# A change to a kernel

A Trainium2 kernel in Tile for eight cores. Each change is traced through the code before it is run; then its result is given, and at the end why.

## The inputs

From the reference program:

~~~python
D_MODEL = 2048
BATCH = 1
SEQ = 256
DEPTH = 2
N_MIXERS = 2
EPS = 1e-6
CONV_WIDTH = 4
SSD_EXPAND = 2
SSD_D_INNER = SSD_EXPAND * D_MODEL
SSD_HEAD_DIM = 64
SSD_HEADS = SSD_D_INNER // SSD_HEAD_DIM
SSD_GROUPS = 8
SSD_HEADS_PER_GROUP = SSD_HEADS // SSD_GROUPS
SSD_D_STATE = 128
SSD_CHUNK = 128
SSD_BC_WIDTH = SSD_GROUPS * SSD_D_STATE
SSD_CONV_DIM = SSD_D_INNER + 2 * SSD_BC_WIDTH
SSD_PROJ = SSD_D_INNER + SSD_CONV_DIM + SSD_HEADS
ML_D_INNER = 2 * D_MODEL
ML_HEADS = 8
ML_V_DIM = ML_D_INNER // ML_HEADS
ML_QK_DIM = ML_V_DIM // 2
ML_QK_WIDTH = 2 * ML_HEADS * ML_QK_DIM
ML_CHUNK = 64
ML_PROJ = ML_QK_WIDTH + 3 * ML_D_INNER + 2 * ML_HEADS
N_SSD = (DEPTH + 1) // 2
N_ML = DEPTH // 2
kernel_name = "hybrid_ssd_mlstm_adaln_trunk"
F32 = jnp.float32
~~~

The reference program's inputs, by name, type and shape, before any split over the cores:

~~~text
x: bfloat16 [1, 256, 2048]
c: bfloat16 [1, 2048]
norm_w: bfloat16 [2, 2048]
ada_w: bfloat16 [2, 2048, 6144]
ada_b: bfloat16 [2, 6144]
ssd_w_in: bfloat16 [1, 2048, 10304]
ssd_conv_w: bfloat16 [1, 4, 6144]
ssd_conv_b: bfloat16 [1, 6144]
ssd_dt_bias: bfloat16 [1, 64]
ssd_a_log: bfloat16 [1, 64]
ssd_d: bfloat16 [1, 64]
ssd_norm_w: bfloat16 [1, 4096]
ssd_w_out: bfloat16 [1, 4096, 2048]
ml_w_in: bfloat16 [1, 2048, 16400]
ml_conv_w: bfloat16 [1, 4, 4096]
ml_conv_b: bfloat16 [1, 4096]
ml_igate_b: bfloat16 [1, 8]
ml_fgate_b: bfloat16 [1, 8]
ml_norm_w: bfloat16 [1, 4096]
ml_w_out: bfloat16 [1, 4096, 2048]
final_norm_w: bfloat16 [2048]
~~~

## The kernel

This version passes the check below. Parts that the changes do not touch are left out, as marked.

~~~python
from concourse import mybir
import concourse.bass as bass
BF = mybir.dt.bfloat16
F32 = mybir.dt.float32
AF = mybir.ActivationFunctionType
ALU = mybir.AluOpType
AX = mybir.AxisListType
ALL = ("core_a", "core_b", "hbm")
GROUPS = [list(range(8))]
EPS = 1e-6
def input_shard_spec():
    return {
        "ssd_w_out": (None, ALL, None),
        "ml_w_out": (None, ALL, None),
        "ssd_norm_w": (None, ALL),
        "ml_norm_w": (None, ALL),
        "ssd_dt_bias": (None, ALL),
        "ssd_a_log": (None, ALL),
        "ssd_d": (None, ALL),
        "ml_igate_b": (None, ALL),
        "ml_fgate_b": (None, ALL),
    }
def kernel(tc, ins, outs):
    nc = tc.nc
    pe, act, dve, pool, sp = nc.tensor, nc.scalar, nc.vector, nc.gpsimd, nc.sync
# ... lines 26 to 32 left out
    with stack:
# ... lines 34 to 39 left out
        def acc_t():
            return psA.tile([128, 4, 128], F32, name="acc")
        def mm_t():
            return psM.tile([128, 512], F32, name="mm")
        def sm_t():
            return psS.tile([128, 512], F32, name="sm")
        def wchunk():
            return wp.tile([128, 16, 256], BF, name="wch")
        def t_(shape, dt, name, tag=None):
            return cst.tile(shape, dt, name=name, tag=tag or name)
        def tt(out, a, b, op):
            return dve.tensor_tensor(out=out, in0=a, in1=b, op=op)
        def sts(out, a, s, op0, b, op1):
            return dve.scalar_tensor_tensor(out=out, in0=a, scalar=s, in1=b, op0=op0, op1=op1)
        ET = mybir.EngineType
# ... lines 55 to 59 left out
        onesb = t_([128, 128], BF, "onesb")
        dve.memset(onesb[:], 1.0)
        onesf = t_([128, 128], F32, "onesf")
# ... lines 63 to 94 left out
        def ada_bias(l):
            act.dma_start(out=rowsE[0:6, :],
                          in_=ab[l, :, ds(apid * 256, 256)].rearrange("s (j f) -> s j f", f=128))
        tiny = t_([1, 2], F32, "tiny")
        def preload(f):
            act.activation(tiny[0:1, 0:1], nhalf[0:1, 0:1], f)
# ... lines 101 to 106 left out
        sp.dma_start(out=xt[0][:], in_=xv[:, 0, :])
        ada = [ins["ada_w"][l].rearrange("(k p) c -> p k c", p=128) for l in range(2)]
        lds = []
        def load_ada(l, s, parts=4):
            w = wchunk()
            n = 16 // parts
            for h in range(parts):
                lds.append(sp.dma_start(out=w[:, n * h:n * h + n, :],
                                        in_=ada[l][:, n * h:n * h + n, ds(pid * 256 + s * 2048, 256)]))
            return w
        w_sc0 = load_ada(0, 1)
        w_sh0 = load_ada(0, 0)
        sp.dma_start(out=xt[1][:], in_=xv[:, 1, :])
# ... lines 120 to 125 left out
        def dep(inst, on, sync, reason):
            nm = lambda x: getattr(x, "ins", x)
            tc.add_manual_dep(nm(inst), nm(on).name, mybir.DependencyInfo(
                mybir.DependencyClass.Sync if sync else mybir.DependencyClass.NoSync, mybir.DependencyReason.DATA), reason=reason)
        Wi = ins["ssd_w_in"][0].rearrange("(k p) c -> p k c", p=128)
        Wm = ins["ml_w_in"][0].rearrange("(k p) c -> p k c", p=128)
        def load_cols(W, off, stride):
            w = wchunk()
            for h in range(4):
                lds.append(sp.dma_start(out=w[:, 4 * h:4 * h + 4, :], in_=W[:, 4 * h:4 * h + 4, ds(pid * stride + off, 256)]))
            return w
# ... lines 137 to 139 left out
        sp.dma_start(out=w_dt[:], in_=Wi[:, :, ds(pid * 8 + 10240, 8)])
        w_x.append(load_cols(Wi, 4096 + 256, 512))
        ident = t_([128, 128], BF, "ident")
        dve.tensor_copy(ident[:], identf[:])
        def gemv(ps, off, w):
            for j in range(2):
                for k in range(16):
                    o = 2 * (off + j)
                    pe.matmul(ps[:, o:o + 2], w[:, k, j * 128:(j + 1) * 128], c2[:, k, :], start=(k == 0), stop=(k == 15))
        def exchange(dst, src, stream, **kw):
            with tc.collective(replica_groups=GROUPS, shared_outs=[dst], sems=1, stream=stream) as cc:
                inc = cc.remote_dma_broadcast_einops(dst, src, remote_sem=cc.sems[0], **kw)
                cc.wait_inc(cc.sems[0], inc, acquire=[dst])
                return cc.last_trigger
        def fold2(out, ps, n, bias):
            v = ps[:, 0:2 * n].rearrange("p (c two) -> p c two", two=2)
            tt(out, v[:, :, 0], bias, ALU.add)
            tt(out, out, v[:, :, 1], ALU.add)
# ... lines 158 to 163 left out
        def colscale(out, col, n=128):
            dg = t_([n, n], F32, "dg%d" % n if n < 128 else "dg")
            dve.tensor_scalar(out=dg[0:n, 0:n], in0=identf[0:n, 0:n], scalar1=col, scalar2=None, op0=ALU.mult)
            pe.matmul(out, onesf[0:n, :], dg[0:n, 0:n], start=True, stop=True)
        def x_square(h):
            junk = t_([128, 2048], BF, "junk", ("eAA", "eAB")[h])
            act.activation(junk[:], xt[h][:], AF.Square, accum_out=ssx[:, h:h + 1])
        def x_rstd(h):
            dve.tensor_scalar(out=ssx[:, h:h + 1], in0=ssx[:, h:h + 1], scalar1=1.0 / 2048, scalar2=EPS, op0=ALU.mult, op1=ALU.add)
            powx.append(pool.tensor_tensor(out=rx[:, h:h + 1], in0=ssx[:, h:h + 1], in1=nhalf[:], op=ALU.pow))
        def x_bc_mm(h):
            ps = sm_t()
            colscale(ps[:, 0:128], rx[:, h:h + 1])
            return ps
        def x_bcast(h):
            ps = x_bc_mm(h)
            dve.tensor_copy(rbs[h][:], ps[:, 0:128])
        def x_tr(h, kk, eng=None):
            ev = x_tr_mm(h, kk)
            ev(eng)
# ... lines 184 to 190 left out
            def ev(eng):
                if eng is act:
                    act.copy(o, v)
                else:
                    dve.tensor_copy(o, v)
            return ev
        def x_norm(h, kks=range(4)):
            for kk in kks:
                tt(xnT[h][kk // 2][:, 4 * (kk % 2):4 * (kk % 2) + 4, :], xTr[:, 4 * kk:4 * kk + 4, 128 * h:128 * h + 128],
                   rbs[h][:].unsqueeze(1).to_broadcast([128, 4, 128]), ALU.mult)
        def warm_up(n, mm=False):
            warm = mm_t()[:].rearrange("p (a b) -> p a b", a=4) if mm else psY.tile([128, 4, 128], F32, name="yps")
            for _ in range(n):
                pe.matmul(warm if mm else warm[:], ident[:], negm[:].unsqueeze(1).to_broadcast([128, 4, 128]), start=True, stop=True)
# ... lines 205 to 210 left out
        ps = sm_t()
# ... lines 212 to 224 left out
        ps = sm_t()
# ... lines 226 to 249 left out
        def prs_make():
            ps = sm_t()
            pe.matmul(ps[:, 0:32], rows[0:64, :], ident[0:64, 16:48], start=True, stop=True)
            pe.matmul(ps[:, 32:40], onesb[0:1, :], brow[0:1, 16:24], start=True, stop=True)
            for i in range(2):
                pe.matmul(ps[0:8, 40 + i:41 + i], brow[0:1, 8 * i:8 * i + 8], onesb[0:1, 0:1], start=True, stop=True)
            dve.tensor_copy(prsT[:], ps[:, 0:32])
            dve.tensor_copy(hb[:], ps[:, 32:40])
            dve.tensor_copy(hcol[:], ps[0:8, 40:42])
        def dg_build(js, eng):
            return [eng.tensor_scalar(out=dgx[:, j, k, :], in0=ident[:], scalar1=prs[:, 4 * k + j:4 * k + j + 1], scalar2=None, op0=ALU.mult)
                    for j in js for k in range(4)]
# ... lines 262 to 267 left out
        def load_wout(name):
            Wo = ins[name][0].rearrange("(k p) d -> p k d", p=128)
            res = []
            for i in range(2):
                w = wp.tile([128, 4, 1024], BF, name="wch")
                for h in range(4):
                    lds.append(sp.dma_start(out=w[:, h, :], in_=Wo[:, h, 1024 * i:1024 * i + 1024]))
                res.append(w)
            return res
# ... lines 277 to 282 left out
        sp.dma_start(out=wgr[:], in_=Wm[:, :, 16384:16400])
        ig = len(lds)
        w_og = [load_cols(Wm, 8192 + 256 * i, 512) for i in range(2)]
# ... lines 286 to 289 left out
        w_o2 = load_wout("ml_w_out")
        w_g1 = load_ada(1, 2)
        fnr = t_([8, 256], BF, "fnr")
        sp.dma_start(out=fnr[:], in_=ins["final_norm_w"].rearrange("(b f) -> b f", f=256))
        Acol = t_([8, 1], F32, "Acol")
        DI = t_([128, 8, 128], BF, "DI")
        def di_make():
            for h in range(8):
                dve.tensor_scalar(out=DI[:, h, :], in0=ident[:], scalar1=hb[:, h:h + 1], scalar2=None, op0=ALU.mult)
# ... lines 299 to 316 left out
        HE = [dve, dve, pool, dve, dve, dve, pool, dve, act, dve, dve, pool, dve, act, dve, act]
# ... lines 318 to 322 left out
        def dt_mm():
            psd = sm_t()
            psc = psd[:, 256:258]
            for k in range(16):
                pe.matmul(psd[0:40, 0:256], aWb[:, k, :], xTr[:, k, :], start=(k == 0), stop=(k == 15))
            for k in range(16):
                pe.matmul(psc[0:8, 0:2], w_dt[:, k, :], sh2[:, k, :], start=(k == 0), stop=(k == 15))
            return psd, psc
# ... lines 331 to 338 left out
        na3 = t_([72, 256], BF, "na3", "xb")
        def proj(w, h_of, mid=None):
            ps = acc_t()
            for j in range(2):
                for k in range(16):
                    pe.matmul(ps[:, j, :], w[:, k, 128 * j:128 * j + 128], h_of(k), start=(k == 0), stop=(k == 15))
                if mid is not None and j == 0:
                    mid()
            return ps[:, 0:2, :]
        def h1(h):
            return lambda k: hT[h][:, k, :]
# ... lines 350 to 356 left out
        BLK = {"AA": (0, 0), "AB": (0, 1), "BB": (1, 1)}
        def dt_rest(psd, psc):
            act.copy(dlo[:], psd[32:40, 0:256])
            tt(dtc[:], psc[0:8, 0:1], hcol[:, 0:1], ALU.add)
            tt(dtc[:], psc[0:8, 1:2], dtc[:], ALU.add)
            tt(dlo[:], psd[0:8, 0:256], dlo[:], ALU.add)
            for t in range(2):
                tt(dlo[:, 128 * t:128 * t + 128], dlo[:, 128 * t:128 * t + 128], rbs[t][0:8, :], ALU.mult)
            act.activation(dtr[:], dlo[:], AF.Softplus, bias=dtc[:])
            preload(AF.Exp)
        def av_make():
            dve.tensor_scalar(out=avr[:], in0=dtr[:], scalar1=Acol[:], scalar2=-1.0, op0=ALU.mult, op1=ALU.mult)
            dve.tensor_tensor_scan(out=acs[:], data0=ones8[:], data1=avr[:], initial=0.0, op0=ALU.mult, op1=ALU.add)
            dve.tensor_copy(a3[0:8, :], acs[:])
            tt(ares[:, 0, :], acs[:], a3[0:8, :], ALU.subtract)
            dve.tensor_copy(amid[:], ares[:, 0, :])
            dve.tensor_copy(a3[32:40, :], ares[:, 0, :])
            tt(ares[:, 1, :], ares[:, 0, :], amid[:], ALU.subtract)
            dve.tensor_copy(a3[64:72, :], ares[:, 1, :])
            dve.tensor_scalar(out=na3[:], in0=a3[:], scalar1=-1.0, scalar2=None, op0=ALU.mult)
        def dts_make():
            ps = sm_t()
            for t in range(2):
                pe.matmul(ps[:, 8 * t:8 * t + 8], dtr[:, 128 * t:128 * t + 128], identf[0:8, 0:8], start=True, stop=True)
            dve.tensor_copy(dts[:], ps[:, 0:16].rearrange("p (t h) -> p t h", t=2))
        def e_blk(nm):
            sb, tb = BLK[nm]
            E_ = t_([128, 8, 128], F32, "E" + nm, "e" + nm)
            for q in range(2):
                ps = mm_t()
                v = ps[:].rearrange("p (a b) -> p a b", a=4)
                pe.matmul(v, na3[:, 128 * sb:128 * sb + 128], i3[:, 4 * q:4 * q + 4].unsqueeze(2).to_broadcast([72, 4, 128]),
                          start=True, stop=False, skip_group_check=True)
                for i in range(4):
                    h = 4 * q + i
                    pe.matmul(v[:, i, :], i3[:, h:h + 1].to_broadcast([72, 128]), a3[:, 128 * tb:128 * tb + 128],
                              start=False, stop=(i == 3 and sb != tb), skip_group_check=True)
                if sb == tb:
                    pe.matmul(v, ident[:], negm[:].unsqueeze(1).to_broadcast([128, 4, 128]),
                              start=False, stop=True, skip_group_check=True)
                act.activation(E_[:, 4 * q:4 * q + 4, :], v, AF.Exp)
            Ed[nm] = E_
        def xres_make():
            ps = mm_t()
            for k in range(16):
                pe.matmul(ps[:, 32 * k:32 * k + 32], xo[:, 128 * k:128 * k + 128], ident[0:32, 0:32], start=True, stop=True)
            act.copy(xres[:].rearrange("p a b -> p (a b)"), ps[:])
        def rms_col(pcol, extra=None):
            col = t_([128, 1], F32, "rcol")
            if extra is None:
                dve.tensor_scalar(out=col[:], in0=pcol, scalar1=1.0 / 512, scalar2=EPS, op0=ALU.mult, op1=ALU.add)
            else:
                sts(col[:], pcol, 1.0 / 512, ALU.mult, extra, ALU.add)
            pool.tensor_tensor(out=col[:], in0=col[:], in1=nhalf[:], op=ALU.pow)
            return col
        def conv(out, src, t0, w, b, n=128):
            dve.tensor_scalar(out=out[0], in0=src[0][:, t0:t0 + n], scalar1=w[0][0], scalar2=b[0], op0=ALU.mult, op1=ALU.add)
            dve.tensor_scalar(out=out[1], in0=src[1][:, t0:t0 + n], scalar1=w[1][0], scalar2=b[1], op0=ALU.mult, op1=ALU.add)
            for k in range(1, 4):
                for i in range(2):
                    sts(out[i], src[i][:, t0 + k:t0 + k + n], w[i][k], ALU.mult, out[i], ALU.add)
        def s_x(i, h, mid=None):
            ps = proj(w_x[i], h1(h), mid)
            act.copy(xpre[:, 2 * i:2 * i + 2, 3 + 128 * h:131 + 128 * h], ps)
        def s_xconv(h):
            t0 = 128 * h
            pc = mm_t()
            pe.matmul(pc[:], onesb[0:1, :], brow[0:1, 24:536], start=True, stop=False, skip_group_check=True)
            for j in range(4):
                for k in range(4):
                    pe.matmul(pc[:, 128 * j:128 * j + 128], xpre[:, j, t0 + k:t0 + k + 128], dgx[:, j, k, :],
                              start=False, stop=(j == 3 and k == 3), skip_group_check=True)
            act.activation(xs[:, h, :], pc[:], AF.Silu)
        def s_xdt(h):
            tt(xdt[:, h, :].rearrange("p (h c) -> p h c", h=8), xs[:, h, :].rearrange("p (h c) -> p h c", h=8),
               dts[:, h, :].unsqueeze(2).to_broadcast([128, 8, 64]), ALU.mult)
        def s_bc(h):
            t0 = 128 * h
            ps = proj(w_bc, h1(h))
            act.copy(xpre[:, 4:6, 3 + t0:131 + t0], ps)
        def s_bcconv():
            cv = t_([128, 2, 256], F32, "cvbc", "cvq")
            conv([cv[:, b, :] for b in range(2)], [xpre[:, 4 + b] for b in range(2)], 0,
                 [[prs[:, 16 + 4 * b + k:17 + 4 * b + k] for k in range(4)] for b in range(2)], [prs[:, 24 + b:25 + b] for b in range(2)], 256)
            act.activation(bc[:], cv[:], AF.Silu)
        def s_cb(h, only=None):
            t0 = 128 * h
            for nm in ([only] if only else ["AA"] if h == 0 else ["AB", "BB"]):
                sb = BLK[nm][0]
                pc = mm_t()
                pe.matmul(pc[:, 0:128], bc[:, 0, 128 * sb:128 * sb + 128], bc[:, 1, t0:t0 + 128], start=True, stop=True)
                cb = t_([128, 128], F32, "cb" + nm)
                dve.tensor_copy(cb[:], pc[:, 0:128])
                M = t_([128, 8, 128], BF, "M" + nm)
                for q in range(2):
                    tt(M[:, 4 * q:4 * q + 4, :], Ed[nm][:, 4 * q:4 * q + 4, :], cb[:].unsqueeze(1).to_broadcast([128, 4, 128]), ALU.mult)
                Md[nm] = M
        st = {}
        def s_y(h):
            yps = psY.tile([128, 4, 128], F32, name="yps")
            st["y"] = yps
            for j in range(4):
                for hh in range(2):
                    hd = 2 * j + hh
                    o = yps[64 * hh:64 * hh + 64, j, :]
                    c = slice(64 * hd, 64 * hd + 64)
                    pe.matmul(o, xs[:, h, c], DI[:, hd, :], start=True, stop=False, skip_group_check=True)
                    if h == 0:
                        pe.matmul(o, xdt[:, 0, c], Md["AA"][:, hd, :], start=False, stop=True, skip_group_check=True)
                    else:
                        pe.matmul(o, xdt[:, 0, c], Md["AB"][:, hd, :], start=False, stop=False, skip_group_check=True)
                        pe.matmul(o, xdt[:, 1, c], Md["BB"][:, hd, :], start=False, stop=True, skip_group_check=True)
        def s_z(i, h):
            if i == 0:
                st["sz%d" % h] = t_([128, 4, 128], F32, "sz%d" % h, ("sz", "n10")[h])
            act.activation(st["sz%d" % h][:, 2 * i:2 * i + 2, :], proj(w_z[i], h1(h)), AF.Silu)
        def s_gate(i, h):
            if i == 0:
                st["sq"] = t_([128, 4, 128], BF, "sq")
                st["pss"] = sm_t()
            sz, sq, pss, yps = st["sz%d" % h], st["sq"], st["pss"], st["y"]
            s = slice(2 * i, 2 * i + 2)
            tt(sz[:, s, :], yps[:, s, :], sz[:, s, :], ALU.mult)
            act.activation(sq[:, s, :], sz[:, s, :], AF.Square)
            tt(gTs[h][:, s, :], sz[:, s, :], prs[:, 26 + 2 * i:28 + 2 * i].unsqueeze(2).to_broadcast([128, 2, 128]), ALU.mult)
        def s_ss(i):
            for j in range(2 * i, 2 * i + 2):
                pe.matmul(st["pss"][:, 0:1], st["sq"][:, j, :], onesb[:, 0:1], start=(j == 0), stop=(j == 3))
        def fscale(extra=None):
            return fscale2(rms_col(st["pss"][:, 0:1], extra))
        def fscale2(col):
            dg = t_([128, 128], F32, "dg")
            dve.tensor_scalar(out=dg[:], in0=identf[:], scalar1=col[:], scalar2=None, op0=ALU.mult)
            return dg
        def fbcast(fb, dg):
            pb = sm_t()
            pe.matmul(pb[:, 0:128], onesf[:], dg[:], start=True, stop=True)
            dve.tensor_copy(fb[:], pb[:, 0:128])
        obfs = {}
        def o_mm(w_o, y, kk):
            ps = acc_t()
            for k2 in range(4):
                k = 4 * kk + k2
                w = w_o[k // 8]
                c = (k % 8) * 128
                for j in range(4):
                    pe.matmul(ps[:, k2, :], w[:, j, c:c + 128], y[:, j, :], start=(j == 0), stop=(j == 3))
            return ps
        def o_ev(ps, fb, kk):
            if kk == 0:
                st["obf"] = t_([128, 8, 16, 16], BF, "obf", "n00")
            tt(st["obf"][:, :, 4 * kk:4 * kk + 4, :].rearrange("p s k t -> p k s t"),
               ps[:].rearrange("p k (s t) -> p k s t", s=8),
               fb[:].rearrange("p (s t) -> p s t", s=8).unsqueeze(1).to_broadcast([128, 4, 8, 16]), ALU.mult)
        def o_send(tag):
            rcv = t_([128, 8, 256], BF, "rcv", "n01")
            st["trig"] = exchange(rcv[:], st["obf"][:].rearrange("p s k t -> p s (k t)"), tag, rearrange="R p S f -> S p R f")
            return rcv
        def g_ev(ps, kk):
            if kk == 0:
                st["obf"] = t_([128, 2, 8, 8, 16], BF, "obf", "n00")
                st["rcv"] = t_([128, 2, 8, 128], BF, "rcv", "n01")
            r = 2 * kk
            tt(st["obf"][:, kk // 2, :, 4 * (kk % 2):4 * (kk % 2) + 4, :].rearrange("p s k t -> p k s t"),
               ps[:].rearrange("p k (s t) -> p k s t", s=8),
               M2[:, r:r + 2, :].rearrange("p r j -> p (r j)").unsqueeze(2).unsqueeze(3).to_broadcast([128, 4, 8, 16]), ALU.mult)
        def exchange2(pairs, stream, **kw):
            with tc.collective(replica_groups=GROUPS, shared_outs=[d for d, _ in pairs], sems=2, stream=stream) as cc:
                incs = []
                for i, (d, src) in enumerate(pairs):
                    incs.append(cc.remote_dma_broadcast_einops(d, src, remote_sem=cc.sems[i], **kw))
                for i, (d, src) in enumerate(pairs):
                    cc.wait_inc(cc.sems[i], incs[i], acquire=[d])
                return cc.last_trigger
        def g_send(tag):
            st["trig"] = exchange2([(st["rcv"][:, i], st["obf"][:, i].rearrange("p s k t -> p s (k t)")) for i in range(2)],
                                   tag, rearrange="R p S f -> S p R f")
        def g_sum0(h):
            ps = mm_t()
            for i in range(2):
                pe.matmul(ps[:, 0:256], ident[:], x1s[h][:, i].rearrange("p k t -> p (k t)"), start=(i == 0), stop=False, skip_group_check=True)
            return ps
        def g_sum(ps, rcv, i):
            for r in range(8):
                pe.matmul(ps[:, 128 * i:128 * i + 128], ident[:], rcv[:, i, r, :], start=False, stop=(r == 7), skip_group_check=True)
        def o_sum(rcv, tag, on_pe):
            if not on_pe:
                sm = t_([128, 256], F32, "psum_" + tag, "rsum")
                dve.tensor_reduce(out=sm[:], in_=rcv[:].rearrange("p r f -> p f r"), axis=AX.X, op=ALU.add)
                return sm[:]
            ps = mm_t()
            for r in range(8):
                pe.matmul(ps[:, 0:256], ident[:], rcv[:, r, :], start=(r == 0), stop=(r == 7))
            return ps[:, 0:256]
        mg = t_([128, 2], F32, "mg")
        MG = t_([128, 8, 2], F32, "MG")
# ... lines 553 to 559 left out
        def v4(ap):
            return ap.rearrange("p (r j) t -> p r j t", r=8)
        def v3(ap):
            return ap.rearrange("p a b -> p (a b)")
        def mf(M):
            return M.unsqueeze(3).to_broadcast([128, 8, 2, 16])
        def prm2_make():
            ps = sm_t()
            pe.matmul(ps[:, 0:32], rows2[:], ident[0:64, 0:32], start=True, stop=True)
            p2 = t_([128, 32], F32, "prm2")
            dve.tensor_copy(p2[:], ps[:, 0:32])
            return p2
        def mod_gate0():
            ps = sm_t()
            gemv(ps, 0, w_a1[0])
            fold2(mg[:], ps, 2, prm[:, 4:6])
            exchange(MG[:], mg[:], "mg", repeat="R p f -> S p R f")
        def mod_1(i):
            if i == 0:
                st["pm"] = sm_t()
            gemv(st["pm"], 2 * i, w_a1[1 + i])
            if i == 1:
                fold2(m1[:], st["pm"], 4, prm2[:, 0:4])
                sts(m1[:, 2:4], m1[:, 2:4], 1.0, ALU.add, prm[:, 8:10], ALU.mult)
                dep(lds[ig], exchange(M1[:], m1[:], "m1", repeat="R p f -> S p R f"), True, "loads behind the exchange")
        def b_x1(h, P1):
            X = x1[h]
            tt(v4(X[:]), P1.rearrange("p (r j t) -> p r j t", r=8, j=2), mf(MG[:]), ALU.mult)
            tt(X[:], X[:], xres[:, :, 16 * h:16 * h + 16], ALU.add)
            sqo = t_([128, 16, 16], BF, "sqo")
            act.activation(sqo[:], X[:], AF.Square)
            st["sqo"] = sqo
        def b_ss():
            pss = sm_t()
            for k in range(16):
                pe.matmul(pss[0:16, 0:1], st["sqo"][:, k, :], onesb[:, 0:1], start=(k == 0), stop=(k == 15))
            col = t_([16, 1], F32, "col16")
            dve.tensor_scalar(out=col[:], in0=pss[0:16, 0:1], scalar1=1.0 / 2048, scalar2=EPS, op0=ALU.mult, op1=ALU.add)
            pool.tensor_tensor(out=col[:], in0=col[:], in1=nhalf[0:16, :], op=ALU.pow)
            st["col"] = col
        def h2_col():
            pb = sm_t()
            colscale(pb[:, 0:16], st["col"][:], 16)
            return pb
        def b_h2(h, pb):
            xa = t_([128, 16, 16], F32, "xa")
            tt(xa[:], x1[h][:], pb[:, 0:16].unsqueeze(1).to_broadcast([128, 16, 16]), ALU.mult)
            hown = t_([128, 16, 16], BF, "hown")
            tt(v4(xa[:]), v4(xa[:]), mf(M1[:, :, 2:4]), ALU.mult)
            tt(v4(hown[:]), v4(xa[:]), mf(M1[:, :, 0:2]), ALU.add)
            return exchange(hT2[:, h], v3(hown[:]), "h2%d" % h, repeat="R p f -> S p R f")
        def b_nat(h, engs):
            for k in range(0, 16, 2):
                eng = engs[k // 2 % len(engs)]
                (eng.copy if eng is act else eng.tensor_copy)(
                    hT2n[:, k:k + 2, 128 * h:128 * h + 128].rearrange("p k (r t) -> p k r t", r=8),
                    hT2[:, h, :, 16 * k:16 * k + 32].rearrange("p r (k t) -> p k r t", k=2))
# ... lines 617 to 620 left out
        def ptt(out, a, b, op):
            return pool.tensor_tensor(out=out, in0=a, in1=b, op=op)
        ptt(aW[:].rearrange("p (r j) c -> p r j c", j=2), w_dt[:].rearrange("p (r j) c -> p r j c", j=2),
            M0[:, :, 2:4].unsqueeze(3).to_broadcast([128, 8, 2, 8]), ALU.mult)
        pool.tensor_copy(aWb[:, :, 0:8], aW[:])
        ptt(aWb[:, :, 32:40], aW[:], aWb[:, :, 0:8], ALU.subtract)
        pool.tensor_copy(sh2[:, :, 0].rearrange("p (r j) -> p r j", j=2), M0[:, :, 0:2])
        ptt(sh2[:, :, 1].rearrange("p (r j) -> p r j", j=2), M0[:, :, 0:2], sh2[:, :, 0].rearrange("p (r j) -> p r j", j=2), ALU.subtract)
        rb_ps = sm_t()
        s_x(0, 0, lambda: pe.matmul(rb_ps[:, 0:128], onesf[:], dg[:], start=True, stop=True))
        dve.tensor_copy(rbs[1][:], rb_ps[:, 0:128])
        x_norm(1)
# ... lines 633 to 638 left out
        for i_ in dg_build([0, 1], pool):
            dep(i_, ph, False, "h first")
        def late(**kw):
            dep(pool.dma_start(**kw), ph, False, "h first")
        for h in range(2):
            late(out=xo[16 * h:16 * h + 16, :], in_=ins["x"][0, ds(gpid * 16 + 128 * h, 16), :])
        late(out=rows2[0:6, :], in_=ab[1, :, ds(gpid * 256, 256)].rearrange("s (j f) -> s j f", f=128))
        for qk in range(2):
            late(out=rows2[6 + 8 * qk:14 + 8 * qk, :],
                           in_=ins["ml_conv_w"][0, :, ds(gpid * 256 + 2048 * qk, 256)].rearrange("k (j f) -> k j f", f=128))
        mcb = ins["ml_conv_b"][0].rearrange("(q c) -> q c", q=2)
        late(out=rows2[22:26, :], in_=mcb[:, ds(gpid * 256, 256)].rearrange("q (j f) -> q j f", f=128))
        late(out=rows2[26:30, :], in_=ins["ml_norm_w"].rearrange("l (j f) -> (l j) f", f=128))
        gbr = t_([1, 2], BF, "gbr")
        late(out=gbr[0:1, 0:1], in_=ins["ml_igate_b"][0:1, :])
        late(out=gbr[0:1, 1:2], in_=ins["ml_fgate_b"][0:1, :])
        dt_rest(psd, psc)
        s_x(0, 1)
        s_x(1, 0)
        for b in range(3):
            dve.tensor_copy(i3[32 * b:32 * b + 8, :], ident[32 * b:32 * b + 8, 32 * b:32 * b + 8])
        av_make()
        sel8 = t_([8, 16, 8], BF, "sel8")
        dve.tensor_copy(sel8[:], ident[0:8, 0:8].unsqueeze(1).to_broadcast([8, 16, 8]))
        s_x(1, 1)
        dts_make()
        dg_build([2, 3], dve)
        s_bc(0)
        e_blk("AA")
        xres_make()
        s_bc(1)
        di_make()
        e_blk("AB")
        e_blk("BB")
        preload(AF.Silu)
        s_bcconv()
        s_xconv(0)
        s_z(0, 0)
        s_cb(0)
        s_xdt(0)
        s_xconv(1)
        s_cb(1, "AB")
        s_z(1, 0)
# ... lines 682 to 686 left out
        s_ss(1)
        dg = fscale()
        p0 = o_mm(w_o1, gTs[0], 0)
        p1 = o_mm(w_o1, gTs[0], 1)
        fbcast(fbs[0], dg)
        o_ev(p0, fbs[0], 0)
        p0 = p1
        o_ev(p0, fbs[0], 1)
        for kk in range(2, 4):
            p0 = o_mm(w_o1, gTs[0], kk)
            o_ev(p0, fbs[0], kk)
        rcvA = o_send("x1a")
        prm2 = prm2_make()
        mod_gate0()
        s_xdt(1)
        s_cb(1, "BB")
        mod_1(0)
        s_z(1, 1)
        mod_1(1)
        P1A = o_sum(rcvA, "x1a", True)
        s_y(1)
        warm_up(1, True)
        b_x1(0, P1A)
        s_gate(0, 1)
        b_ss()
        warm_up(3, True)
        s_gate(1, 1)
        s_ss(0)
        s_ss(1)
        col = rms_col(st["pss"][:, 0:1])
        p0 = o_mm(w_o1, gTs[1], 0)
        pb = h2_col()
        dg = fscale2(col)
        tg = b_h2(0, pb)
        dep(lds[ig + 5], tg, True, "loads behind the exchange")
        p1 = o_mm(w_o1, gTs[1], 1)
        fbcast(fbs[1], dg)
        o_ev(p0, fbs[1], 0)
        p0 = p1
        o_ev(p0, fbs[1], 1)
        for kk in range(2, 4):
            p0 = o_mm(w_o1, gTs[1], kk)
            o_ev(p0, fbs[1], kk)
        rcvB = o_send("x1b")
        dep(lds[ig + 7], st["trig"], True, "loads behind the exchange")
        wg = t_([128, 16, 2], BF, "wg")
        for i in range(2):
            dve.tensor_copy(wg[:, :, i:i + 1], wgr[:, :, ds(vpid + 8 * i, 1)])
        gb = t_([128, 2], F32, "gb")
        ps = sm_t()
        pe.matmul(ps[:, 0:2], onesb[0:1, :], gbr[0:1, :], start=True, stop=True)
        dve.tensor_copy(gb[:], ps[:, 0:2])
        dve.tensor_scalar(out=gb[:, 1:2], in0=gb[:, 1:2], scalar1=-1.0, scalar2=None, op0=ALU.mult)
        gcol = t_([128, 2, 2], F32, "gcol")
        uc = t_([128, 2], F32, "uc")
        MtA = t_([1, 2, 128], F32, "MtA")
        nMt = t_([1, 2, 128], F32, "nMt")
        nFM = t_([1, 2, 128], F32, "nFM")
        Fr = t_([1, 2, 128], F32, "Fr")
        ur = t_([1, 2, 128], F32, "ur")
        EE = {nm: t_([128, 128], F32, "EE" + nm) for nm in BLK}
        PP = {nm: t_([128, 128], BF, "PP" + nm) for nm in BLK}
# ... lines 749 to 753 left out
        vb = t_([128, 2, 512], BF, "vb", "MAB")
        yTs = [t_([128, 4, 128], BF, "yT%d" % h, "gT%d" % h) for h in range(2)]
        fb2 = [t_([128, 128], F32, "fbm%d" % h, "fb%d" % h) for h in range(2)]
        def h2(h):
            return lambda k: hT2[:, h, :, 16 * k:16 * k + 16]
        def nms(h):
            return ["AA"] if h == 0 else ["AB", "BB"]
        def m_qk(i, h):
            t0 = 128 * h
            ps = proj((w_q, w_k)[i], h2(h))
            act.copy(qpre[:, 2 * i:2 * i + 2, 3 + t0:131 + t0], ps)
        def m_gates(h):
            t0 = 128 * h
            pg = sm_t()
            for k in range(16):
                pe.matmul(pg[:, 0:2], hT2n[:, k, t0:t0 + 128], wg[:, k, :], start=(k == 0), stop=(k == 15))
            dve.tensor_scalar(out=gcol[:, h, 0:1], in0=pg[:, 0:1], scalar1=gb[:, 0:1], scalar2=None, op0=ALU.add)
            act.activation(gcol[:, h, 1:2], pg[:, 1:2], AF.Softplus, scale=-1.0, bias=gb[:, 1:2])
        def m_scan(h):
            pr = sm_t()
            pe.matmul(pr[0:1, 0:128], gcol[:, h, 1:2], tri[:, 0:128], start=True, stop=True)
            pe.matmul(pr[0:1, 128:256], gcol[:, h, 0:1], identf[:], start=True, stop=True)
            if h:
                dve.tensor_scalar(out=Fr[:, h, :], in0=pr[0:1, 0:128], scalar1=Fr[:, 0, 127:128], scalar2=None, op0=ALU.add)
            else:
                dve.tensor_copy(Fr[:, h, :], pr[0:1, 0:128])
            tt(ur[:, h, :], pr[0:1, 128:256], Fr[:, h, :], ALU.add)
            dve.tensor_tensor_scan(out=MtA[:, h, :], data0=zeror[:], data1=ur[:, h, :],
                                   initial=(0.0 if h == 0 else MtA[:, 0, 127:128]), op0=ALU.max, op1=ALU.max)
            dve.tensor_scalar(out=nMt[:, h, :], in0=MtA[:, h, :], scalar1=-1.0, scalar2=None, op0=ALU.mult)
            tt(nFM[:, h, :], Fr[:, h, :], MtA[:, h, :], ALU.subtract)
        def m_uc(h):
            pu = sm_t()
            pe.matmul(pu[:, 0:1], ur[:, h, :], onesf[0:1, 0:1], start=True, stop=True)
            dve.tensor_copy(uc[:, h:h + 1], pu[:, 0:1])
        def m_E(h):
            pE = sm_t()
            for i, nm in enumerate(nms(h)):
                diag = BLK[nm][0] == BLK[nm][1]
                o = pE[:, 128 * i:128 * i + 128]
                pe.matmul(o, onesf[0:1, :], nMt[:, h, :], start=True, stop=not diag, skip_group_check=True)
                if diag:
                    pe.matmul(o, ident[:], negm[:], start=False, stop=True, skip_group_check=True)
            pe.matmul(pE[:, 256:257], nFM[:, h, :], onesf[0:1, 0:1], start=True, stop=True)
            for i, nm in enumerate(nms(h)):
                act.activation(EE[nm][:], pE[:, 128 * i:128 * i + 128], AF.Exp, bias=uc[:, BLK[nm][0]:BLK[nm][0] + 1])
            act.activation(em[:, h:h + 1], pE[:, 256:257], AF.Exp)
        def m_conv(h, ii):
            t0 = 128 * h
            if ii[0] == 0:
                st["cv"] = t_([128, 4, 128], F32, "cvq")
            col = lambda i, k: prm2[:, 6 + 8 * (i // 2) + 2 * k + i % 2:7 + 8 * (i // 2) + 2 * k + i % 2]
            conv([st["cv"][:, i, :] for i in ii], [qpre[:, i] for i in ii], t0,
                 [[col(i, k) for k in range(4)] for i in ii], [prm2[:, 22 + i:23 + i] for i in ii])
        def m_silu(h):
            t0 = 128 * h
            act.activation(qkT[:, :, t0:t0 + 128], st["cv"][:], AF.Silu)
        def m_S(h):
            t0 = 128 * h
            pS = mm_t()
            for i, nm in enumerate(nms(h)):
                sb = BLK[nm][0]
                for j in range(2):
                    pe.matmul(pS[:, 128 * i:128 * i + 128], qkT[:, 2 + j, 128 * sb:128 * sb + 128], qkT[:, j, t0:t0 + 128],
                              start=(j == 0), stop=(j == 1))
            for i, nm in enumerate(nms(h)):
                sts(PP[nm][:], pS[:, 128 * i:128 * i + 128], 1.0 / 16, ALU.mult, EE[nm][:], ALU.mult)
        def m_v(i, h):
            t0 = 128 * h
            ps = acc_t()
            for k in range(16):
                pe.matmul(ps[:, 0:2, :].rearrange("p a b -> p (a b)"), hT2n[:, k, t0:t0 + 128], w_v[i][:, k, :], start=(k == 0), stop=(k == 15))
            act.mul(vb[:, h, 256 * i:256 * i + 256], ps[:, 0:2, :].rearrange("p a b -> p (a b)"), 0.5)
        def m_num(h):
            nm_ = nms(h)
            pd = sm_t()
            for i, nm in enumerate(nm_):
                pe.matmul(pd[:, 0:1], PP[nm][:], onesb[:, 0:1], start=(i == 0), stop=(i == len(nm_) - 1))
            nps = psY.tile([128, 4, 128], F32, name="yps")
            st["n"] = nps
            for j in range(4):
                c = slice(128 * j, 128 * j + 128)
                for i, nm in enumerate(nm_):
                    pe.matmul(nps[:, j, :], vb[:, BLK[nm][0], c], PP[nm][:], start=(i == 0), stop=(i == len(nm_) - 1))
            m = mx[:, h, :]
            dve.tensor_copy(m[:, 0:1], pd[:, 0:1])
            sts(m[:, 0:1], m[:, 0:1], -1.0, ALU.mult, m[:, 0:1], ALU.max)
            tt(m[:, 0:1], m[:, 0:1], em[:, h:h + 1], ALU.max)
            sts(m[:, 1:2], m[:, 0:1], EPS, ALU.mult, m[:, 0:1], ALU.mult)
        def m_om(i, h):
            if i == 0:
                st["og"] = t_([128, 4, 128], F32, "og", "sz")
            act.activation(st["og"][:, 2 * i:2 * i + 2, :], proj(w_og[i], h2(h)), AF.Tanh, scale=0.5)
        def m_o(i, h):
            if i == 0:
                st["gn%d" % h] = t_([128, 4, 128], F32, "gn%d" % h, ("MBB", "eAB")[h])
                st["sq"] = t_([128, 4, 128], BF, "sq")
                st["pss"] = sm_t()
            og, gn, sq = st["og"], st["gn%d" % h], st["sq"]
            s = slice(2 * i, 2 * i + 2)
            sts(v3(og[:, s, :]), v3(og[:, s, :]), 1.0, ALU.add, v3(st["n"][:, s, :]), ALU.mult)
            act.activation(sq[:, s, :], og[:, s, :], AF.Square)
            tt(gn[:, s, :], og[:, s, :], prm2[:, 26 + 2 * i:28 + 2 * i].unsqueeze(2).to_broadcast([128, 2, 128]), ALU.mult)
        def m_z(i, h):
            if i == 0:
                st["szm"] = t_([128, 4, 128], F32, "szm", "eAA")
            s = slice(2 * i, 2 * i + 2)
            ps = proj(w_mz[i], h2(h))
            act.activation(st["szm"][:, s, :], ps, AF.Silu)
        def m_y(i, h):
            s = slice(2 * i, 2 * i + 2)
            gn = st["gn%d" % h]
            if i == 0:
                tt(gn[:], gn[:], fb2[h][:].unsqueeze(1).to_broadcast([128, 4, 128]), ALU.mult)
            tt(yTs[h][:, s, :], gn[:, s, :], st["szm"][:, s, :], ALU.mult)
        def mod_2():
            ps = sm_t()
            gemv(ps, 0, w_g1)
            fold2(m2[:], ps, 2, prm2[:, 4:6])
            exchange(M2[:], m2[:], "m2", repeat="R p f -> S p R f")
        fin = [t_([128, 8, 256], BF, "fin%d" % h, "n1%d" % h) for h in range(2)]
        ov = outs[0][0].rearrange("(h r t) (b d) -> h (t b) r d", h=2, t=16, b=8)
        fnw = t_([128, 256], BF, "fnw")
        x1s = [t_([128, 2, 16, 16], BF, "x1s%d" % h, ("xs", "xdt")[h]) for h in range(2)]
        def x1_split(h):
            pool.tensor_copy(x1s[h][:, 0], x1[h][:])
            pool.tensor_tensor(out=x1s[h][:, 1], in0=x1[h][:], in1=x1s[h][:, 0], op=ALU.subtract)
        def f_x2(h, P2):
            X = P2.rearrange("p (k t) -> p k t", k=16)
            sqf = t_([128, 16, 16], F32, "sqf")
            act.activation(sqf[:], X, AF.Square)
            xb = t_([128, 2, 16, 8], BF, "xb")
            st["xb"] = xb
            for f in range(2):
                act.copy(xb[:, f].rearrange("p t b -> p b t"),
                                                          X.rearrange("p (b f) t -> p f b t", f=2)[:, f])
            ss = t_([128, 16], F32, "ss")
            dve.tensor_reduce(out=ss[:], in_=sqf[:].rearrange("p k t -> p t k"), axis=AX.X, op=ALU.add)
            ss8 = t_([128, 16, 8], F32, "ss8")
            st["ss8"] = ss8
            dve.tensor_copy(ss8[:], ss[:].unsqueeze(2).to_broadcast([128, 16, 8]))
        def f_mm():
            xb = st["xb"]
            pf = mm_t()
            for f in range(2):
                pe.matmul(pf[:, 128 * f:128 * f + 128], xb[:, f].rearrange("p t b -> p (t b)"), ident[:], start=True, stop=True)
            pss = sm_t()
            pe.matmul(pss[:, 0:1], st["ss8"][:].rearrange("p a b -> p (a b)"), onesf[:, 0:1], start=True, stop=True)
            r2 = t_([128, 1], F32, "r2")
            dve.tensor_scalar(out=r2[:], in0=pss[:, 0:1], scalar1=1.0 / 2048, scalar2=EPS, op0=ALU.mult, op1=ALU.add)
            pool.tensor_tensor(out=r2[:], in0=r2[:], in1=nhalf[:], op=ALU.pow)
            fo = t_([128, 256], BF, "fo")
            st["fo"] = fo
            sts(fo[:], pf[:, 0:256], r2[:], ALU.mult, fnw[:], ALU.mult)
        def f_send(h):
            exchange2([(fin[h][c], st["fo"][c]) for c in (slice(0, 64), slice(64, 128))], "fin%d" % h, repeat="R p f -> S p R f")
        def f_out(h, on=None):
            for i in range(2):
                c = slice(64 * i, 64 * i + 64)
                d_ = (sp, act)[i].dma_start(out=ov[h, c], in_=fin[h][c])
                if on is not None:
                    dep(d_, on, True, "stores behind the exchange")
        preload(AF.Softplus)
        b_nat(0, [dve, act, dve, pool])
        m_qk(0, 0)
        m_qk(1, 0)
        P1B = o_sum(rcvB, "x1b", True)
        b_x1(1, P1B)
        m_gates(0)
        preload(AF.Exp)
        m_conv(0, [0, 1])
        m_om(0, 0)
        m_scan(0)
        b_ss()
        m_om(1, 0)
        tg = b_h2(1, h2_col())
        m_uc(0)
        dep(lds[iz + 2], tg, True, "loads behind the exchange")
        m_conv(0, [2, 3])
        m_E(0)
        preload(AF.Silu)
        m_silu(0)
        m_v(0, 0)
        m_v(1, 0)
        b_nat(1, [pool])
        m_S(0)
        m_qk(0, 1)
        m_num(0)
        m_o(0, 0)
        m_o(1, 0)
        preload(AF.Softplus)
        m_qk(1, 1)
        m_gates(1)
        s_ss(0)
        s_ss(1)
        col = rms_col(st["pss"][:, 0:1], mx[:, 0, 1:2])
        m_conv(1, [0, 1])
        dgA = fscale2(col)
# ... lines 952 to 954 left out
        m_z(1, 0)
        m_uc(1)
        m_y(0, 0)
        m_y(1, 0)
        preload(AF.Exp)
        m_E(1)
        m_conv(1, [2, 3])
        preload(AF.Silu)
# ... lines 963 to 965 left out
        m_S(1)
        m_om(0, 1)
        m_num(1)
        m_om(1, 1)
        m_o(0, 1)
        m_o(1, 1)
        mod_2()
        for h in range(2):
            x1_split(h)
        for kk in range(4):
            p0 = o_mm(w_o2, yTs[0], kk)
            g_ev(p0, kk)
        g_send("x2a")
        rcvA = st["rcv"]
        s_ss(0)
        s_ss(1)
        dgB = fscale(mx[:, 1, 1:2])
        m_z(0, 1)
        ps = sm_t()
        pe.matmul(ps[:, 0:256], sel8[:].rearrange("p a b -> p (a b)"), fnr[:], start=True, stop=True)
        dve.tensor_copy(fnw[:], ps[:, 0:256])
        P2 = g_sum0(0)
        g_sum(P2, rcvA, 0)
        fbcast(fb2[1], dgB)
        g_sum(P2, rcvA, 1)
        m_y(0, 1)
        f_x2(0, P2[:, 0:256])
        m_z(1, 1)
        m_y(1, 1)
        f_mm()
        f_send(0)
        for kk in range(4):
            p0 = o_mm(w_o2, yTs[1], kk)
            g_ev(p0, kk)
        g_send("x2b")
        rcvB = st["rcv"]
        P2 = g_sum0(1)
        warm_up(4)
        g_sum(P2, rcvB, 0)
        warm_up(2)
        f_out(0, st["trig"])
        g_sum(P2, rcvB, 1)
        f_x2(1, P2[:, 0:256])
        f_mm()
        f_send(1)
        f_out(1)
~~~

## The check

Each version is built for the chip and then run in the instruction-level simulator with its race detector on. The run must end, and the outputs must be finite and agree with the reference within bounds. A version can fail by a data race, a semaphore race, a deadlock, NaN or inf, wrong values, a read of memory that it has not written, or a refusal by the build. The simulator fills memory that was never written with NaN and refuses most reads of bytes that still belong to an earlier tile. Tile gives a tile its slot at its first write; tiles of one tag take their slots in the order in which the code first writes them, while other ready work may be reordered; a deadlock over slots is found when the kernel is built.

## Change 1, to the kernel above

~~~diff
--- before.py
+++ after.py
@@ -493,14 +493,15 @@
             pe.matmul(pb[:, 0:128], onesf[:], dg[:], start=True, stop=True)
             dve.tensor_copy(fb[:], pb[:, 0:128])
         obfs = {}
-        def o_mm(w_o, y, kk):
+        def o_mm(w_o, y, kk, js=((0, 1, 2, 3),)):
             ps = acc_t()
-            for k2 in range(4):
-                k = 4 * kk + k2
-                w = w_o[k // 8]
-                c = (k % 8) * 128
-                for j in range(4):
-                    pe.matmul(ps[:, k2, :], w[:, j, c:c + 128], y[:, j, :], start=(j == 0), stop=(j == 3))
+            for j_ in js:
+                for k2 in range(4):
+                    k = 4 * kk + k2
+                    w = w_o[k // 8]
+                    c = (k % 8) * 128
+                    for j in j_:
+                        pe.matmul(ps[:, k2, :], w[:, j, c:c + 128], y[:, j, :], start=(j == 0), stop=(j == 3), skip_group_check=len(js) > 1)
             return ps
         def o_ev(ps, fb, kk):
             if kk == 0:
@@ -702,14 +703,13 @@
         s_cb(1, "BB")
         mod_1(0)
         s_z(1, 1)
-        mod_1(1)
         P1A = o_sum(rcvA, "x1a", True)
         s_y(1)
-        warm_up(1, True)
         b_x1(0, P1A)
         s_gate(0, 1)
+        mod_1(1)
         b_ss()
-        warm_up(3, True)
+        warm_up(2, True)
         s_gate(1, 1)
         s_ss(0)
         s_ss(1)
@@ -718,7 +718,7 @@
         pb = h2_col()
         dg = fscale2(col)
         tg = b_h2(0, pb)
-        dep(lds[ig + 5], tg, True, "loads behind the exchange")
+        dep(lds[ig + 4], tg, True, "loads behind the exchange")
         p1 = o_mm(w_o1, gTs[1], 1)
         fbcast(fbs[1], dg)
         o_ev(p0, fbs[1], 0)
@@ -771,6 +771,7 @@
             act.activation(gcol[:, h, 1:2], pg[:, 1:2], AF.Softplus, scale=-1.0, bias=gb[:, 1:2])
         def m_scan(h):
             pr = sm_t()
+            st["pr"] = pr
             pe.matmul(pr[0:1, 0:128], gcol[:, h, 1:2], tri[:, 0:128], start=True, stop=True)
             pe.matmul(pr[0:1, 128:256], gcol[:, h, 0:1], identf[:], start=True, stop=True)
             if h:
@@ -783,9 +784,9 @@
             dve.tensor_scalar(out=nMt[:, h, :], in0=MtA[:, h, :], scalar1=-1.0, scalar2=None, op0=ALU.mult)
             tt(nFM[:, h, :], Fr[:, h, :], MtA[:, h, :], ALU.subtract)
         def m_uc(h):
-            pu = sm_t()
-            pe.matmul(pu[:, 0:1], ur[:, h, :], onesf[0:1, 0:1], start=True, stop=True)
-            dve.tensor_copy(uc[:, h:h + 1], pu[:, 0:1])
+            pu = st["pr"]
+            pe.matmul(pu[:, 256:257], ur[:, h, :], onesf[0:1, 0:1], start=True, stop=True)
+            dve.tensor_copy(uc[:, h:h + 1], pu[:, 256:257])
         def m_E(h):
             pE = sm_t()
             for i, nm in enumerate(nms(h)):
@@ -840,10 +841,10 @@
             sts(m[:, 0:1], m[:, 0:1], -1.0, ALU.mult, m[:, 0:1], ALU.max)
             tt(m[:, 0:1], m[:, 0:1], em[:, h:h + 1], ALU.max)
             sts(m[:, 1:2], m[:, 0:1], EPS, ALU.mult, m[:, 0:1], ALU.mult)
-        def m_om(i, h):
+        def m_om(i, h, mid=None):
             if i == 0:
                 st["og"] = t_([128, 4, 128], F32, "og", "sz")
-            act.activation(st["og"][:, 2 * i:2 * i + 2, :], proj(w_og[i], h2(h)), AF.Tanh, scale=0.5)
+            act.activation(st["og"][:, 2 * i:2 * i + 2, :], proj(w_og[i], h2(h), mid), AF.Tanh, scale=0.5)
         def m_o(i, h):
             if i == 0:
                 st["gn%d" % h] = t_([128, 4, 128], F32, "gn%d" % h, ("MBB", "eAB")[h])
@@ -878,39 +879,34 @@
         def x1_split(h):
             pool.tensor_copy(x1s[h][:, 0], x1[h][:])
             pool.tensor_tensor(out=x1s[h][:, 1], in0=x1[h][:], in1=x1s[h][:, 0], op=ALU.subtract)
-        def f_x2(h, P2):
-            X = P2.rearrange("p (k t) -> p k t", k=16)
-            sqf = t_([128, 16, 16], F32, "sqf")
-            act.activation(sqf[:], X, AF.Square)
-            xb = t_([128, 2, 16, 8], BF, "xb")
-            st["xb"] = xb
-            for f in range(2):
-                act.copy(xb[:, f].rearrange("p t b -> p b t"),
-                                                          X.rearrange("p (b f) t -> p f b t", f=2)[:, f])
-            ss = t_([128, 16], F32, "ss")
-            dve.tensor_reduce(out=ss[:], in_=sqf[:].rearrange("p k t -> p t k"), axis=AX.X, op=ALU.add)
-            ss8 = t_([128, 16, 8], F32, "ss8")
-            st["ss8"] = ss8
-            dve.tensor_copy(ss8[:], ss[:].unsqueeze(2).to_broadcast([128, 16, 8]))
+        def f_x2(P2, i):
+            if i == 0:
+                st["sqf"] = t_([128, 16, 16], BF, "sqf")
+                st["xb"] = t_([128, 2, 16, 8], BF, "xb")
+            X = P2[:, 128 * i:128 * i + 128].rearrange("p (k t) -> p k t", k=8)
+            act.activation(st["sqf"][:, 8 * i:8 * i + 8, :], X, AF.Square)
+            dve.tensor_copy(st["xb"][:, :, :, 4 * i:4 * i + 4].rearrange("p f t b -> p f b t"), X.rearrange("p (b f) t -> p f b t", f=2))
         def f_mm():
-            xb = st["xb"]
+            pss = sm_t()
+            for k in range(16):
+                pe.matmul(pss[:, 0:1], st["sqf"][:, k, :].unsqueeze(2).to_broadcast([128, 16, 8]), onesb[:, 0:1], start=(k == 0), stop=(k == 15))
             pf = mm_t()
             for f in range(2):
-                pe.matmul(pf[:, 128 * f:128 * f + 128], xb[:, f].rearrange("p t b -> p (t b)"), ident[:], start=True, stop=True)
-            pss = sm_t()
-            pe.matmul(pss[:, 0:1], st["ss8"][:].rearrange("p a b -> p (a b)"), onesf[:, 0:1], start=True, stop=True)
+                pe.matmul(pf[:, 128 * f:128 * f + 128], st["xb"][:, f].rearrange("p t b -> p (t b)"), ident[:], start=True, stop=True)
             r2 = t_([128, 1], F32, "r2")
             dve.tensor_scalar(out=r2[:], in0=pss[:, 0:1], scalar1=1.0 / 2048, scalar2=EPS, op0=ALU.mult, op1=ALU.add)
             pool.tensor_tensor(out=r2[:], in0=r2[:], in1=nhalf[:], op=ALU.pow)
+            fw = t_([128, 256], F32, "fw")
+            tt(fw[:], pf[:, 0:256], fnw[:], ALU.mult)
             fo = t_([128, 256], BF, "fo")
             st["fo"] = fo
-            sts(fo[:], pf[:, 0:256], r2[:], ALU.mult, fnw[:], ALU.mult)
+            dve.tensor_scalar(out=fo[:], in0=fw[:], scalar1=r2[:], scalar2=None, op0=ALU.mult)
         def f_send(h):
             exchange2([(fin[h][c], st["fo"][c]) for c in (slice(0, 64), slice(64, 128))], "fin%d" % h, repeat="R p f -> S p R f")
         def f_out(h, on=None):
             for i in range(2):
                 c = slice(64 * i, 64 * i + 64)
-                d_ = (sp, act)[i].dma_start(out=ov[h, c], in_=fin[h][c])
+                d_ = (sp, sp if on is not None else act)[i].dma_start(out=ov[h, c], in_=fin[h][c])
                 if on is not None:
                     dep(d_, on, True, "stores behind the exchange")
         preload(AF.Softplus)
@@ -925,12 +921,13 @@
         m_om(0, 0)
         m_scan(0)
         b_ss()
-        m_om(1, 0)
+        def mid():
+            m_uc(0)
+            m_E(0)
+        m_om(1, 0, mid)
         tg = b_h2(1, h2_col())
-        m_uc(0)
         dep(lds[iz + 2], tg, True, "loads behind the exchange")
         m_conv(0, [2, 3])
-        m_E(0)
         preload(AF.Silu)
         m_silu(0)
         m_v(0, 0)
@@ -989,23 +986,25 @@
         fbcast(fb2[1], dgB)
         g_sum(P2, rcvA, 1)
         m_y(0, 1)
-        f_x2(0, P2[:, 0:256])
+        for i in range(2):
+            f_x2(P2, i)
         m_z(1, 1)
         m_y(1, 1)
         f_mm()
         f_send(0)
         for kk in range(4):
-            p0 = o_mm(w_o2, yTs[1], kk)
+            p0 = o_mm(w_o2, yTs[1], kk, ((0, 1), (2, 3)) if kk == 0 else ((0, 1, 2, 3),))
             g_ev(p0, kk)
         g_send("x2b")
         rcvB = st["rcv"]
         P2 = g_sum0(1)
         warm_up(4)
         g_sum(P2, rcvB, 0)
+        f_x2(P2, 0)
         warm_up(2)
         f_out(0, st["trig"])
         g_sum(P2, rcvB, 1)
-        f_x2(1, P2[:, 0:256])
+        f_x2(P2, 1)
         f_mm()
         f_send(1)
         f_out(1)
~~~

### Trace

1. The hunks, in order.
 - `o_mm` gains `js`, a split of the j loop over passes; it touches one `acc` tile `[128, 4, 128]` F32.
 - `mod_1(1)` moves below `s_gate(0, 1)`, and the warm-ups go from 1+3 to 2; this touches tag `sm` (`st["pm"]`), `m1` and `M1`.
 - The load dependency goes from `ig + 5` to `ig + 4`.
 - `m_scan` stores `pr`; `m_uc` writes its column 256 instead of a new `sm` tile.
 - `m_om` gains `mid`.
 - `f_x2` works in halves, with `sqf` BF and `xb` on DVE; `f_mm` reduces `sqf` on PE and adds `fw`; `f_out` puts both stores on `sp` when `on` is given.
 - `m_uc(0)` and `m_E(0)` move into the middle of `m_om(1, 0)`.
 - The tail calls `f_x2` per half, and `o_mm` with `((0, 1), (2, 3))` for kk 0 of half 1.

2. `o_mm`, default `js`. There is one pass with `j_ = (0, 1, 2, 3)`: for k2 = 0 the four j, then k2 = 1, and so on. Each group is complete before the next `start=True`, and `skip_group_check` is False. This is the old order, so these calls are unchanged.

3. `o_mm(w_o2, yTs[1], 0, ((0, 1), (2, 3)))`. The tile has 4 x 128 x 4 = 2048 bytes per partition, exactly one bank. All four groups, columns 0-127, 128-255, 256-383 and 384-511, share that bank and all four quadrants (M is 128). Question: do the partial sums of pass one survive until pass two?
 - Pass one, k2 = 0: j = 0 has `start=True`, clears the bank's bits, writes and sets columns 0-127; j = 1 adds.
 - k2 = 1: j = 0 again has `start=True`. The Trainium skill's PSUM page states that a first matmul clears the written-bits of the whole 2 KiB bank on each quadrant written. The bits of columns 0-127 are now clear; their data stay.
 - k2 = 2 clears columns 128-255, and k2 = 3 clears 256-383. After pass one only columns 384-511 have bits set.
 - Pass two, k2 = 0, j = 2: `start=(j == 0)` is False, and the bits of 0-127 are clear, so the matmul overwrites w0·y0 + w1·y1 with w2·y2 and sets the bits; j = 3 adds. The result is w2·y2 + w3·y3.
 - k2 = 1 and k2 = 2 go the same way. At k2 = 3 the bits are set, so j = 2 and 3 add and the sum is right.
 Three of four 128-column groups lose half of their contraction. `skip_group_check=len(js) > 1` only turns the group check off, so that check does not object. PE executes matmuls in program order, so no schedule mends this.

4. Where that goes. `g_ev(p0, 0)` multiplies the tile by `M2` into `st["obf"][:, 0, :, 0:4]`; `g_send("x2b")` sends it, and `g_sum` adds it to `x1s[1]`. Every core calls `o_mm` alike, so three of the 16 k blocks of the second half's residual update get only two of four j terms from every core. The final norm then spreads a small scale error over the rest. Everything is finite and written: the overwrite leaves defined data, so neither NaN nor an unwritten read follows.

5. `mod_1(1)` moved. `st["pm"]` stays live from `mod_1(0)` to `fold2`. Between them `s_z` uses `acc`, `o_sum` uses `mm`, and `s_y` uses `yps`; `s_gate(0, 1)` creates an `sm` tile whose first write is in `s_ss(0)`, after. No `sm` slot is claimed between. `M1` is read first in `b_h2`, later in the code. `b_x1` reads `MG`, from `mod_gate0`, so it does not need `M1`. Closed.

6. `dep(lds[ig + 4], tg, ...)`. `w_og[0]` occupies `lds[ig]` to `lds[ig + 3]`, and `w_og[1]` starts at `ig + 4`. `b_h2(0, pb)` needs `x1`, `col` and `M1`, not `w_og`; its trigger cannot wait on that load. No cycle.

7. `m_uc` in `pr`. `pr` has 512 F32 columns, so 256 is inside. The `start=True` at 256 clears bits, not the data of 0-255. Those are read by the `Fr` and `ur` instructions, and `ur` is the matmul's own operand. `uc` is copied from column 256 after it is written. Between, `b_ss` and `h2_col` may want `sm` slots: in code order `b_ss` writes `pss` while `pr` lives. Two live `sm` tiles already occur, `psd` beside `rb_ps` as far as printed (the pool line is left out). No cycle is shown.

8. `mid` in `proj`. It runs after group j = 0 is closed. `m_E` writes another tile, `pE`, and the j = 1 group of `acc` is untouched by its starts. `uc[:, 0:1]` is written before `EE` reads it as bias. `Exp` was preloaded. Closed.

9. `f_x2` and `f_mm`. For i = 0, columns 0-127 cover k 0-7: `sqf[:, 0:8]` and `xb[..., 0:4]`; i = 1 fills the rest before `f_mm`. The `xb` views are both `[128, 2, 4, 16]`. The stationary `sqf[:, k, :]` broadcast gives 16 x 8 = 128 columns in (t b) order, which matches `xb`, and the 16 matmuls form one group over bf16 operands. `fw` and `fo` are written before their reads, with PSUM as only one input of the `tt`. In the tail `f_x2(P2, 0)` reads the bank that `g_sum(P2, rcvB, 1)` writes; Tile serialises same-bank accesses of two engines. Reads leave the bits alone, so i = 1 still adds onto `g_sum0`'s data.

10. `f_out(0, ...)`: both stores are on `sp`, source and destination unchanged, each with its dependency. Closed.

11. Ranking. Step 3 is the one fault and is certain on every schedule: later starts in one bank clear the bits of unfinished groups, and pass two overwrites. The forecast is finite but wrong values in the second half of the tokens. The remaining doubt is whether the gated update is large enough to leave the bounds, which the printed lines do not show.

Verdict before the run: it gives wrong values (chance of passing: 5 in 100).

### Result

The version was refused by the build.

~~~text
AssertionError: matmul: the stationary operand (lhsT) lowers to [[256, 128], [1, 16], [0, 8]], which must be a [K, M] pattern with exactly one free dimension (got 3 dims including the partition dim); slice or rearrange lhsT so its free dims merge (the compiler back end: "RHS AP can only have one free dimension")
~~~

## Trying a fix

The message describes a stationary operand of 128 partitions at a row of 256 elements with free dims [1, 16] and [0, 8]. That is `st["sqf"][:, k, :].unsqueeze(2).to_broadcast([128, 16, 8])` in `f_mm`: `sqf` has 16 x 16 = 256 elements, and t steps by 1 while b steps by 0, so the dims cannot merge. The change set this off by passing the view as lhsT; step 9 accepted it. A repair has to feed one free dimension; this one keeps the sum on PE. Making `sqf` the moving operand against a ones column gives 16 sums in a row; one small copy repeats each 8 times contiguously, and a K = 1 matmul turns the row into the column. Expanding `sqf` itself would cost 4096 bytes. Step 3's fault in `o_mm` is mended too: with two passes, only the bank's first matmul may start.

~~~diff
--- before.py
+++ after.py
@@ -502,5 +502,6 @@
                     c = (k % 8) * 128
                     for j in j_:
-                        pe.matmul(ps[:, k2, :], w[:, j, c:c + 128], y[:, j, :], start=(j == 0), stop=(j == 3), skip_group_check=len(js) > 1)
+                        pe.matmul(ps[:, k2, :], w[:, j, c:c + 128], y[:, j, :], start=(j == 0 and (k2 == 0 or len(js) == 1)),
+                                  stop=(j == 3 and (k2 == 3 or len(js) == 1)), skip_group_check=len(js) > 1)
             return ps
         def o_ev(ps, fb, kk):
@@ -890,8 +891,11 @@
             pss = sm_t()
             for k in range(16):
-                pe.matmul(pss[:, 0:1], st["sqf"][:, k, :].unsqueeze(2).to_broadcast([128, 16, 8]), onesb[:, 0:1], start=(k == 0), stop=(k == 15))
+                pe.matmul(pss[0:1, 128:144], onesb[:, 0:1], st["sqf"][:, k, :], start=(k == 0), stop=(k == 15))
+            ss8 = t_([1, 16, 8], F32, "ss8", "sqo")
+            dve.tensor_copy(ss8[:], pss[0:1, 128:144].unsqueeze(2).to_broadcast([1, 16, 8]))
             pf = mm_t()
             for f in range(2):
                 pe.matmul(pf[:, 128 * f:128 * f + 128], st["xb"][:, f].rearrange("p t b -> p (t b)"), ident[:], start=True, stop=True)
+            pe.matmul(pss[:, 0:1], ss8[:].rearrange("p a b -> p (a b)"), onesf[0:1, 0:1], start=True, stop=True)
             r2 = t_([128, 1], F32, "r2")
             dve.tensor_scalar(out=r2[:], in0=pss[:, 0:1], scalar1=1.0 / 2048, scalar2=EPS, op0=ALU.mult, op1=ALU.add)
~~~

Every lhsT in `f_mm` now has one free dimension, and row t * 8 + b receives the sum for t. In `o_mm` the first start clears the bank's bits once; the other three column groups overwrite first and add afterwards, so all four j terms stay. `ss8` takes 512 bytes in the slot of `sqo`, which is dead by then, so no space is added. The remaining risk is an `sm` slot cycle around the longer-lived `pr`, or another fault hidden behind the refusal. Chance of passing: 82 in 100.

The patched version passed the check.

The run confirms that the build accepts the row route and that values agree with `o_mm` split; the patched version was not run on a chip. The patch cures both faults. It gives up the purely PE route to the column: a DVE copy into `ss8` and one more matmul now stand in it. Neither edit was run alone, so the run does not prove that step 3's fault would have left the bounds. The printed code shows no other place to mend.

## Why change 1 failed

Outside the DoubleRow modes, the builder takes a stationary operand only as `[K, M]` with one free dimension, and steps 1 and 0 cannot merge into one. That rule comes from the message. Before the change, `ss8` was written out in memory and then flattened.

For `o_mm` the rule is the PSUM page's: a first matmul clears the written-bits of its whole bank on each quadrant that it writes, not the data. One start, on the first matmul in that bank and those quadrants, is sound for groups on disjoint columns there, since later groups find clear bits and overwrite first.

On a chip. The build refuses this version, so no program exists and nothing reaches a chip.

The trace in hindsight. Step 9 is where the forecast failed. It says "The stationary `sqf[:, k, :]` broadcast gives 16 x 8 = 128 columns in (t b) order". It named the operand as stationary and checked its width, order and dtype, but never wrote out its steps.

The printed code gave a cue. The replaced `f_x2` materialised a broadcast of `ss` to `[128, 16, 8]` with `dve.tensor_copy` before `f_mm` used it as stationary, and `sel8` is materialised likewise. The broadcast `i3[:, h:h + 1].to_broadcast([72, 128])` in `e_blk` has one free dimension, and the two-dimensional broadcasts there are moving operands.

Step 3 found a real fault, which the patched version removes; its wrong values were not run, since the build stopped first. Step 11's "the one fault" was therefore false, and so was the verdict of wrong values: the version was refused before any value was computed.

Step 7 ends rightly, since the patched version keeps that hunk and passes, but on weak grounds. In the changed code `h2_col` is called after `m_om(1, 0, mid)` and so after `m_uc(0)`, not between. The call of `dt_mm` that writes `psd` is not printed, so the printed lines do not show `psd` live beside `rb_ps`.

To carry over. When a change feeds a view, broadcast or otherwise strided, straight to a matmul as the stationary operand, write out its step and count pairs and check that the free dimensions merge into one; a matching element count is not enough.
